# A change to a kernel

A Trainium2 kernel in raw Bass. Each change is traced through the code before it is run; then its result is given, and at the end why.

## The inputs

From the reference program:

~~~python
D_MODEL = 1024
BATCH = 1
SEQ = 1024
DEPTH = 1
DEC_BATCH = 8
DEC_SEQ = 1
PAST_LEN = 8192
PAGE_SIZE = 128
MIX_WIDTH = D_MODEL // 4
N_BRANCH = 4
RWKV_HEAD = 64
RWKV_HEADS = MIX_WIDTH // RWKV_HEAD
RWKV_DECAY_LORA = 32
RWKV_AAA_LORA = 32
RWKV_GATE_LORA = 64
RWKV_PROJ = 3 * MIX_WIDTH + RWKV_DECAY_LORA + RWKV_AAA_LORA + RWKV_GATE_LORA
RWKV_GN_EPS = 64e-5
POOL_WINDOWS = (2, 4, 8, 16)
POOL_GROUPS = 4
POOL_GROUP_WIDTH = MIX_WIDTH // POOL_GROUPS
POOL_HIST = 15
CONV_KERNEL = 31
CONV_HIST = CONV_KERNEL - 1
CONV_LN_EPS = 1e-5
SSM_HEAD_DIM = 64
SSM_HEADS = MIX_WIDTH // SSM_HEAD_DIM
SSM_GROUPS = 2
SSM_STATE = 128
SSM_CONV_KERNEL = 4
SSM_CONV_HIST = SSM_CONV_KERNEL - 1
SSM_CHUNK = 128
SSM_CONV_DIM = MIX_WIDTH + 2 * SSM_GROUPS * SSM_STATE
SSM_PROJ = MIX_WIDTH + SSM_CONV_DIM + SSM_HEADS
OFF_POOL = RWKV_PROJ
OFF_CONV = OFF_POOL + MIX_WIDTH
OFF_SSM = OFF_CONV + 2 * MIX_WIDTH
OFF_GATE = OFF_SSM + SSM_PROJ
IN_PROJ = OFF_GATE + N_BRANCH * D_MODEL
~~~

The reference program's inputs, by name, type and shape:

~~~text
x_prompt: float32 [1, 1024, 1024]
x_sample: float32 [8, 1, 1024]
state_rwkv_shift: float32 [1, 8, 896]
state_rwkv_wkv: float32 [1, 8, 4, 64, 64]
state_pool: float32 [1, 8, 15, 256]
state_conv: float32 [1, 8, 30, 256]
state_ssm_conv: float32 [1, 8, 3, 768]
state_ssm: float32 [1, 8, 4, 64, 128]
norm_mix_g: float32 [1, 1024]
w_in: float32 [1, 1024, 6788]
rwkv_mu: float32 [1, 896]
rwkv_w0: float32 [1, 256]
rwkv_w2: float32 [1, 32, 256]
rwkv_a0: float32 [1, 256]
rwkv_a2: float32 [1, 32, 256]
rwkv_g2: float32 [1, 64, 256]
rwkv_kk: float32 [1, 256]
rwkv_ka: float32 [1, 256]
rwkv_rk: float32 [1, 4, 64]
rwkv_ln_g: float32 [1, 256]
rwkv_ln_b: float32 [1, 256]
pool_w: float32 [1, 4, 64, 64]
pool_scale: float32 [1, 256]
conv_w: float32 [1, 31, 256]
conv_b: float32 [1, 256]
conv_ln_g: float32 [1, 256]
conv_ln_b: float32 [1, 256]
ssm_conv_w: float32 [1, 4, 768]
ssm_conv_b: float32 [1, 768]
ssm_dt_bias: float32 [1, 4]
ssm_a_log: float32 [1, 4]
ssm_d: float32 [1, 4]
ssm_norm_g: float32 [1, 256]
w_branch: float32 [1, 4, 256, 1024]
w_out: float32 [1, 1024, 1024]
norm_ffn_g: float32 [1, 1024]
moe_router_group_w: float32 [1, 1024, 4]
moe_router_group_b: float32 [1, 4]
moe_router_expert_w: float32 [1, 1024, 16]
moe_router_expert_b: float32 [1, 16]
moe_w_gate: float32 [1, 16, 1024, 256]
moe_w_up: float32 [1, 16, 1024, 256]
moe_w_down: float32 [1, 16, 256, 1024]
final_norm_g: float32 [1024]
~~~

## The kernel

This version passes the check below. Parts that the changes do not touch are left out, as marked.

~~~python
from contextlib import ExitStack
import numpy as np
import concourse.bass as bass
from concourse import mybir
F32 = mybir.dt.float32
I32 = mybir.dt.int32
ALU = mybir.AluOpType
ACT = mybir.ActivationFunctionType
AX = mybir.AxisListType.X
P = 128
D = 1024
TP = 1024
NSMP = 8
T = TP + NSMP
KT = D // P
NCH = 3
CW = T // NCH
PAD = 30
PW = PAD + T
HD = 64
RC = 64
SC = 128
NITER = TP // SC
CONVK = 31
SSMK = 4
POOLH = 15
NE = 16
NG = 4
HID = 256
BR = 4
DECAY_SCALE = float(np.exp(-0.5))
S_POOL, S_CA, S_CG, S_Z, S_XBC, S_R, S_K, S_V, S_LORA = 0, 2, 4, 6, 8, 14, 16, 18, 20
NSLOT = 21
O_POOL, O_RWKV, O_CONV, O_SSM = 0, 2, 4, 6
N_GATE0 = NSLOT
# ... lines 36 to 43 stand in the diff
GUC = 4
S = P // NS
# ... lines 46 to 55 left out
    _n += _w
NVEC = _n
# ... lines 58 to 64 stand in the diff
NCST = _n
NORM_EPS, LN_EPS, GN_EPS = 1e-6, 1e-5, 64e-5
# ... lines 67 to 69 left out
def constants():
    c = np.zeros((P, NCST), np.float32)
    def put(name, a):
        o, w = CST[name]
        c[:a.shape[0], o:o + w] = a.reshape(a.shape[0], w)
# ... lines 75 to 84 left out
    put("tri", (i[:, None] <= i[None, :]).astype(np.float32))
    put("m_strict_incl", np.stack([upper, incl], 1))
# ... lines 87 to 93 stand in the diff
    put("rank4", np.broadcast_to(np.array([4.0, 3.0, 2.0, 1.0]), (P, 4)))
    token = P * np.arange(NTT)[None, :] + i[:, None]
# ... lines 96 to 107 left out
        self.eng, self.sem, self.n = eng, sem, 0
# ... lines 109 to 112 left out
def build(nc, ins, outs):
    ctx = ExitStack()
    with ctx:
        def sb(name, shape):
            return ctx.enter_context(nc.sbuf_tensor(name, shape, F32))
        sems = {}
        def sem(name):
            if name not in sems:
# ... lines 121 to 126 stand in the diff
        cst = sb("cst", [P, NCST])
        wring = sb("wring", [P, 2, KT, P])
        arena = sb("arena", [P, NSLOT * PW + KT * T + 4 * TP])
        HO = NSLOT * PW
        PR = arena[:, 0:HO].rearrange("p (s w) -> p s w", s=NSLOT)
        H = arena[:, HO:HO + KT * T].rearrange("p (k t) -> p k t", k=KT)
        lora_w = sb("lora_w", [P, 2 * P])
        pool_w = sb("pool_w", [P, 2, P])
        w_dt = sb("w_dt", [P, KT, 32])
        pool_tail = sb("pool_tail", [P, 2, POOLH])
        pool_h = sb("pool_h", [P, 2, NSMP, 16])
        conv_h = sb("conv_h", [P, 2, NSMP, CONVK])
        ssm_h = sb("ssm_h", [P, 6, NSMP, SSMK])
        shift_in = sb("shift_in", [P, 7, NSMP])
        shift_out = sb("shift_out", [P, 7, 1 + NSMP])
        stage = sb("stage", [P, 3, CW])
        kk, bb = (arena[:, HO + KT * T + o:HO + KT * T + o + 2 * TP].rearrange("p (a t) -> p a t", a=2) for o in (0, 2 * TP))
        pc = sb("pc", [P, 2, TP // RC])
        dt_t = sb("dt_t", [P, 9, 4])
        da_t = sb("da_t", [P, 9, 4])
# ... lines 147 to 153 stand in the diff
        idx = ctx.enter_context(nc.sbuf_tensor("idx", [P, 2 * STEPS], I32))
        exps = ctx.enter_context(nc.sbuf_tensor("exps", [P, STEPS, 2, NS], I32))
        ps = ctx.enter_context(nc.psum_tensor("ps", [P, 8, 512], F32))
        def carve(start, *shape):
            n = int(np.prod(shape))
            assert start + n <= SCRW, (start, shape)
            a = scr[:, start:start + n]
            if len(shape) == 1:
                return a
            names = "abcd"[:len(shape)]
            return a.rearrange(f"p ({' '.join(names)}) -> p {' '.join(names)}",
                               **{k: v for k, v in zip(names, shape)})
        def v(name, j=0, w=1):
            o = VEC[name][0] + j
            return vec[:, o:o + w]
        def cc(name, j=0, w=None):
            o, full = CST[name]
            return cst[:, o + j:o + (j + w if w else full)]
        ident, ones, bones, tri = cc("ident"), cc("ones"), cc("bones"), cc("tri")
        def chunk(c):
            return slice(c * CW, (c + 1) * CW)
        def row(slot, a=0, b=T):
            return PR[:, slot, PAD + a:PAD + b]
        def rows(slot, n, a=0, b=T):
            return PR[:, slot:slot + n, PAD + a:PAD + b]
        def ps3(b, w=CW):
            return ps[:, b:b + 3, 0:w]
        def as3(ap):
            return ap.rearrange("p (c w) -> p c w", c=NCH)
        x_t = carve(0, KT, T)
        X_PARTS = ((0, 1), (1, 2), (2, 4), (4, 6), (6, 8))
        STG = stage[:, :, :].rearrange("p a b -> p (a b)")
        RS0 = STG
# ... lines 187 to 199 stand in the diff
        KR = carve(0, 4, 2, P)
        BT, KTB, VV = carve(1024, 4, P), carve(1536, 4, P), carve(2048, 4, P)
        NL, NLB, X1, TT, U = (carve(2560 + 512 * j, 4, P) for j in range(5))
        BM, MK = carve(5120, 4, 2, P), carve(6144, 4, 2, P)
# ... lines 204 to 206 left out
        XC = carve(9480, 6, SC)
# ... lines 208 to 212 left out
        DAI, DTI, AT, TE, DEC = (smallv2[:, 4 * j:4 * j + 4] for j in range(5))
        V1, V2, V3, V4, V5 = (carve(2 * j * T, 2, T) for j in range(5))
        block = ctx.enter_context(nc.Block())
        def bc(ap, shape):
            return ap.to_broadcast(shape)
        def mid(ap, n):
            return ap.unsqueeze(1).to_broadcast([ap.shape[0], n, ap.shape[1]])
        def last(ap, n):
            return ap.unsqueeze(len(ap.shape)).to_broadcast(list(ap.shape) + [n])
        PRF = arena
        GB = [PRF[:, S_XBC * PW:S_XBC * PW + BR * T].rearrange("p (b t) -> p b t", b=BR), carve(4 * T, BR, T)]
        GP = carve(8 * T, 2, CW)
# ... lines 225 to 237 left out
        OH = carve(RO + 621, 2, NTT * NE)
# ... lines 239 to 242 left out
        POSE = carve(_o + 48, NTT * NE)
# ... lines 244 to 261 left out
        YG = [[arena[:, o:o + D] for o in ((8 * PW + NTT * D + (2 * n + c) * D) if 2 * n + c < 16 else (2 * n + c - 16) * D
# ... lines 263 to 281 left out
                sp.wait_ge(sem("dense"), 6 * j - 3)
                load(2 * j, 0)
                sp.wait_ge(sem("dense"), 6 * j)
                load(2 * j + 1, 1)
            sp.wait_ge(sem("dense"), 3 * N_BR0)
# ... lines 287 to 351 left out
            sp.wait_ge(sem("small_out"), 16 * NSMALL_OUT)
# ... lines 353 to 355 left out
        def _(pe):
# ... lines 357 to 362 left out
            def half(slot, c, lo, hi, evac, loaded):
                if lo == 0 and evac is not None:
                    pe.wait_ge(sem("evac"), evac)
                if lo == 0 and c == 0:
                    pe.wait_ge(sem(f"w_in{slot}"), loaded)
                for k in range(lo, hi):
                    mm = pe.matmul(ps[:, c, 0:CW], wring[:, slot, k, :], H[:, k, chunk(c)], start=k == 0, stop=k == KT - 1)
                if hi == KT:
                    mm.then_inc(sem("dense"), 1)
# ... lines 372 to 383 left out
                        mm.then_inc(sem("dense"), 1)
# ... lines 385 to 389 left out
                        mm.then_inc(sem("dense"), 1)
# ... lines 391 to 400 left out
                        pe.wait_ge(sem("evac"), c + 1)
                    mm = pe.matmul(ps[:, c, 0:CW], wring[:, 0, k, :], H[:, k, chunk(c)], start=k == 0, stop=k == KT - 1)
                    if k == KT - 1:
                        mm.then_inc(sem("dense"), 1)
# ... lines 405 to 430 left out
                            mm.then_inc(sem("dt_mm"), 1)
            early = [(NSLOT + g, c) for g in range(G_PRE) for c in range(NCH)]
            def early_gates(k):
                for _ in range(k):
                    n, c = early.pop(0)
                    half(n % 2, c, 0, KT, 3 * n + c - 2, 16 * (n // 2 + 1))
            pe.wait_ge(sem("lora_ev"), 4)
            for t in range(2):
# ... lines 439 to 441 left out
                if t == 1:
                    pe.wait_ge(sem("rw_pre"), 1)
# ... lines 444 to 500 stand in the diff
                    for q in range(4):
                        mm = pe.matmul(ps[:, 3, q * P:(q + 1) * P], KR[:, q, 0, :], BT[:, q, :], start=True, stop=True)
                    mm.then_inc(sem("prod"), 1)
# ... lines 504 to 507 left out
                        mm.then_inc(sem("prod"), 1)
# ... lines 509 to 586 left out
                    for hh in range(4):
                        g, o = hh // 2, 64 * (hh % 2)
                        pe.matmul(ps[o:o + 64, 7, g * P:(g + 1) * P], XDT[:, g, o:o + 64], EE[:, hh, :], start=True, stop=False)
                        mm = pe.matmul(ps[o:o + 64, 7, g * P:(g + 1) * P], HT[:, g, o:o + 64], EA[:, hh, :], start=False, stop=True)
                    mm.then_inc(sem("sy"), 1)
# ... lines 592 to 598 stand in the diff
            pe.wait_ge(sem("evac"), 3 * (NSLOT + g0))
            def late_gates(g):
                n = NSLOT + g
                pe.wait_ge(sem(f"w_in{n % 2}"), 16 * (n // 2 + 1))
                for c in range(NCH):
                    m = 3 * (g - g0) + c
                    if m >= 2:
                        pe.wait_ge(sem("evac"), 3 * (NSLOT + g0) + m - 1)
                    for k in range(KT):
# ... lines 608 to 613 stand in the diff
                mm.then_inc(sem("br_sum"), 1)
# ... lines 615 to 790 left out
        def _(act):
# ... lines 792 to 806 left out
                    act.wait_ge(sem("dense"), m + c + 1)
                    act.wait_ge(sem("small_in"), 16 * NSMALL_IN)
                    A(PR[:, bass.ds(n, 1), PAD + c * CW:PAD + (c + 1) * CW], ps[:, c, 0:CW].unsqueeze(1), ACT.Copy
                      ).then_inc(sem("evac"), 1)
            act.wait_ge(sem("evac"), 6)
# ... lines 812 to 824 left out
                act.wait_ge(sem("evac"), 39)
# ... lines 826 to 836 left out
            act.wait_ge(sem("dt_mm"), 4)
            act.wait_ge(sem("c_ready"), 2)
            A(stage[:, :, :], ps3(3), ACT.Copy).then_inc(sem("dt_ev"), 1)
            def gate_tile(g, bank=lambda c: c):
                for c in range(NCH):
# ... lines 842 to 850 stand in the diff
                A(TM[:, t, 0:TP], LL[:, t, 0:TP], ACT.Exp, scale=-DECAY_SCALE).then_inc(sem("dec_act"), 1)
            A(smp[:, 5, :, :], smp[:, 5, :, :], ACT.Exp, scale=-DECAY_SCALE).then_inc(sem("pre_act"), 1)
            for t in range(2):
# ... lines 854 to 875 stand in the diff
                        a = (kk[64 * h:64 * h + 64, :, bass.ds(i * SC, SC)] if w == 0 else
                             PR[64 * h:64 * h + 64, S_R:S_R + 2, bass.ds(i * SC + PAD, SC)])
                        ins_ = A(KR[64 * h:64 * h + 64, :, w, 64 * h:64 * h + 64].rearrange("p (c t) j -> p c t j", c=2),
# ... lines 879 to 895 stand in the diff
                for n, dst in enumerate((VT, BTT, KTT)):
                    act.wait_ge(sem("turned"), 3 * i + n + 1)
                    A(dst.rearrange("p a b -> p (a b)"), ps[:, 3 + n, :], ACT.Copy).then_inc(sem("turn_c"), 1)
# ... lines 899 to 918 left out
                A(ACB.rearrange("p a b -> p (a b)"), ps[:, 3, :], ACT.Copy).then_inc(sem("acb"), 1)
                act.wait_ge(sem("s1"), 4 * i + 4)
                A(BTOK.rearrange("p a b -> p (a b)"), ps[:, 6, 0:2 * P], ACT.Copy).then_inc(sem("btok"), 1)
                act.wait_ge(sem("acb"), i + 1)
                A(EA, ACB, ACT.Exp).then_inc(sem("ea"), 1)
# ... lines 924 to 933 stand in the diff
            act.wait_ge(sem("st_out"), 32)
            for t in range(2):
                A(V5[:, t, :], row(S_Z + t), ACT.Square).then_inc(sem("br_sq"), 1)
# ... lines 937 to 1030 left out
        def _(dve):
            link = Link(dve, sem("dve_self"))
            tt, ts, stt = nc.vector.tensor_tensor, nc.vector.tensor_scalar, nc.vector.scalar_tensor_tensor
            MUL, ADD, SUB, MAX, MIN, EQ = ALU.mult, ALU.add, ALU.subtract, ALU.max, ALU.min, ALU.is_equal
# ... lines 1035 to 1054 left out
                    dve.wait_ge(sem("dense"), 3 * n + c + 1)
                    tt(row(S_R + n, c * CW, (c + 1) * CW), ps[:, b + c, 0:CW], RS0[:, chunk(c)], MUL).then_inc(sem("evac"), 1)
# ... lines 1057 to 1062 left out
                    dve.wait_ge(sem("dense"), 6)
# ... lines 1064 to 1068 left out
            dve.wait_ge(sem("evac"), 21)
# ... lines 1070 to 1108 left out
            for j in range(CONVK):
                for t in range(2):
                    w = v("conv_w", t * CONVK + j)
# ... lines 1112 to 1135 stand in the diff
            tt(dt_t[0:NSMP, 8, :], ps[0:NSMP, 6, 32:36], vec[0:NSMP, VEC["dt_bias"][0]:VEC["dt_bias"][0] + 4], ADD
# ... lines 1137 to 1217 stand in the diff
                nc.vector.tensor_copy(DAI, da_t[:, bass.ds(i, 1), :].rearrange("p a b -> p (a b)"))
                for n in range(4):
                    dve.wait_ge(sem("prod"), 5 * i + 2 + n)
                    m = cc("m_lev1_incl" if n < 2 else "m_strict_incl")
                    dst = (BM, MK)[n // 2][:, 2 * (n % 2):2 * (n % 2) + 2, :, :].rearrange("p a b c -> p a (b c)")
# ... lines 1223 to 1227 left out
                tt(NLB, NL, mid(cc("m_lev_low", 0, P), 4), MUL).then_inc(sem("lev"), 1)
                for l in range(5):
                    dve.wait_ge(sem("du"), 5 * i + l + 1)
                    ins_ = tt(U, U, ps[:, 7, :].rearrange("p (a b) -> p a b", a=4), SUB)
                    if l < 4:
                        dve.wait_ge(sem("inv_mm"), 4 * i + l + 1)
                        tt(TT, TT, ps[:, 3, :].rearrange("p (a b) -> p a b", a=4), SUB)
                        tt(NLB, NL, mid(cc("m_lev_low", (l + 1) * P, P), 4), MUL).then_inc(sem("lev"), 1)
                        for t in range(6):
                            w = v("ssm_w", t * SSMK + l)
                            src = PR[:, S_XBC + t, bass.ds(i * SC + PAD - (SSMK - 1) + l, SC)]
                            ins_ = (ts(XC[:, t, :], src, w, v("ssm_b", t), MUL, ADD) if l == 0 else
# ... lines 1240 to 1242 left out
                        else:
# ... lines 1244 to 1249 stand in the diff
                        ts(XN[:, t, :], ps[:, 4 + t, 0:P], -1.0, None, MUL).then_inc(sem("xn"), 1)
# ... lines 1251 to 1472 left out
        def _(pool):
# ... lines 1474 to 1484 left out
            pool.wait_ge(sem("evac"), 6)
            link(nc.gpsimd.memset(RESET, 1.0))
            nc.gpsimd.memset(RESET[:, 0:TP:RC], 0.0).then_inc(sem("pads"), 1)
            pool.wait_ge(sem("evac"), 27)
# ... lines 1489 to 1520 left out
                        ins_.then_inc(sem("pool_diff"), 1)
                        pool.wait_ge(sem("pool_diff"), t + 1)
            pool.wait_ge(sem("pool_diff"), 2)
            def out(name, src, name_sem="small_out"):
                pool.dma_start(outs[name], src).then_inc(sem(name_sem), 16)
            out("pool_tail", pool_tail[:, :, :], "gate_out0")
            for t in range(2):
                pool.dma_start(outs["pool_h"][:, t], pool_h[:, t, :, 1:]).then_inc(sem(f"gate_out{t + 1}"), 16)
            pool.wait_ge(sem("lerp"), 1)
# ... lines 1530 to 1557 stand in the diff
                        a = (bb[64 * h:64 * h + 64, :, bass.ds(i * SC, SC)] if src is bb else
                             PR[64 * h:64 * h + 64, src:src + 2, bass.ds(i * SC + PAD, SC)])
# ... lines 1560 to 1572 stand in the diff
            pool.wait_ge(sem("ssm_fin"), 2 * NITER + 2)
            out("wkv_p", ST, "st_out")
            out("ssm_p", HT, "st_out")
            pool.wait_ge(sem("small_out"), 16 * NSMALL_OUT)
# ... lines 1577 to 1615 left out
SPECS = [
# ... lines 1617 to 1630 stand in the diff
    def fm(a):
# ... lines 1632 to 1645 left out
    def put(name, a):
        o, w = VEC[name]
        vec[:, o:o + w] = np.broadcast_to(a, (P, w)) if a.ndim == 1 else a.reshape(P, w)
# ... lines 1649 to 1660 left out
    pool_w = np.zeros((P, 2, P), np.float32)
    for g in range(4):
# ... lines 1663 to 1669 stand in the diff
        "lora_w": np.concatenate([A["rwkv_w2"][0], A["rwkv_a2"][0], A["rwkv_g2"][0]], 0), "pool_w": pool_w,
# ... lines 1671 to 1681 left out
def unpack(r):
    def ft(a):
# ... lines 1684 to 1690 stand in the diff
    wkv_p = np.stack([st[h % 2, :, h // 2, h % 2, :].T for h in range(4)])
    ssm_p = r["ssm_p"].reshape(P, 4, HD).transpose(1, 2, 0)
# ... lines 1693 to 1696 left out
    return tuple(np.ascontiguousarray(a) for a in res)
# ... lines 1698 to 1702 left out
    ins = {n: nc.dram_tensor("in_" + n, s, F32, kind="ExternalInput").ap() for n, s in SPECS}
    outs = {n: nc.dram_tensor("out_" + n, s, F32, kind="ExternalOutput").ap() for n, s in OUTS}
# ... lines 1705 to 1707 left out
~~~

## The check

Each version is built for the chip and then run in the instruction-level simulator with its race detector on. The run must end, and the outputs must be finite and agree with the reference within bounds. A version can fail by a data race, a semaphore race, a deadlock, NaN or inf, wrong values, a read of memory that it has not written, or a refusal by the build. The simulator fills memory that was never written with NaN and refuses most reads of bytes that still belong to an earlier tile.

## Change 1, to the kernel above

~~~diff
--- before.py
+++ after.py
@@ -36,8 +36,9 @@
 N_BR0 = N_GATE0 + BR * KT
 N_OUT0 = N_BR0 + KT
 N_W = N_OUT0
-G_PRE, G_TURN = 4, 3
-G_POST = BR * KT - G_PRE - G_TURN * NITER
+G_PRE, G_POST = 1, 4
+G_TURNS = [4, 4, 4, 3, 3, 3, 3, 3]
+FILLS = 36
 NTT = (T + P - 1) // P
 HALF = D // 2
 NS = 4
@@ -58,7 +59,7 @@
 CST = {}
 _n = 0
 for _name, _w in [("ident", P), ("ones", P), ("bones", P), ("tri", P), ("m_strict_incl", 2 * P), ("m_lev1_incl", 2 * P),
-                  ("m_lev1_low", P), ("m_lev_low", 5 * P), ("imask", HD), ("rcount", 2 * 16), ("rwin", 2), ("rank4", 4),
+                  ("m_lev1_low", P), ("m_lev_low", 5 * P), ("rcount", 2 * 16), ("rwin", 2), ("rank4", 4),
                   ("valid", NTT), ("tokv", 2 * NTT), ("count", P), ("restart", NE * NTT), ("part", 1), ("pick20", 20), ("pick8", NSMP), ("pick20", 20), ("dummy", STEPS)]:
     CST[_name] = (_n, _w)
     _n += _w
@@ -87,7 +88,6 @@
     put("m_lev1_incl", np.stack([-level_up(1), incl], 1))
     put("m_lev1_low", -level_up(1).T)
     put("m_lev_low", np.stack([level_up(b).T for b in LEVELS], 1))
-    put("imask", np.eye(HD)[i % HD])
     win = np.array([[2, 8], [4, 16]])[i // HD]
     put("rcount", 1.0 / np.minimum(np.arange(16)[None, None, :] + 1, win[:, :, None]))
     put("rwin", 1.0 / win)
@@ -121,6 +121,9 @@
                 sems[name] = ctx.enter_context(nc.semaphore(name))
             return sems[name]
         gate_scratch = nc.dram_tensor("gate_scratch", (P, BR * KT, T), F32, kind="Internal").ap()
+        spill = nc.dram_tensor("spill", (P, 6, T), F32, kind="Internal").ap()
+        smp_t = nc.dram_tensor("smp_t", (6, 2, 2 * NSMP, HD), F32, kind="Internal").ap()
+        xs_t = nc.dram_tensor("xs_t", (2, 2 * NSMP, P), F32, kind="Internal").ap()
         h2_rows = nc.dram_tensor("h2_rows", (T, D), F32, kind="Internal").ap()
         y2_rows = nc.dram_tensor("y2_rows", (2 * T + STEPS * P, D), F32, kind="Internal").ap()
         vec = sb("vec", [P, NVEC])
@@ -147,7 +150,9 @@
         smallv = sb("smallv", [P, 16])
         smallv2 = sb("smallv2", [P, 20])
         dsum = sb("dsum", [P, NSMP])
-        smp = sb("smp", [P, 6, 2, NSMP])
+        smp_x = sb("smp_x", [P, 9, 2, NSMP])
+        XS = smp_x[:, 0:3, :, :].rearrange("p a b c -> p (a b) c")
+        smp = smp_x[:, 3:9, :, :]
         SCRW = 10700
         scr = sb("scr", [P, SCRW])
         tick = sb("tick", [P, 4])
@@ -187,13 +192,16 @@
         SG, AA, LL, TM = carve(0, 2, T), carve(2 * T, 2, T), carve(4 * T, 2, T), carve(6 * T, 2, T)
         PA, PB = carve(8 * T, PW), carve(8 * T + PW, PW)
         RESET = STG[:, 0:TP]
-        SW = carve(0, NSMP, 2, HD)
-        XE = [carve(1024 * (1 + j), NSMP, 2, HD) for j in range(2)]
-        SH = carve(3072, NSMP, 2, P)
-        BE = carve(5120, NSMP, 2, P)
-        W2 = carve(7168, NSMP, 2, P)
-        dsm = carve(9216, 16, 16)
-        XS = carve(9472, 6, NSMP)
+        def spare(start, *shape):
+            n = int(np.prod(shape))
+            assert start + n <= 6 * PW
+            return arena[:, start:start + n].rearrange("p (a b c) -> p a b c", a=shape[0], b=shape[1])
+        SW, W = spare(0, 2, NSMP, HD), spare(1024, 2, NSMP, HD)
+        XB = [spare(2048 + 1024 * j, 2, NSMP, HD) for j in range(4)]
+        W2, SH, BX = spare(0, 2, NSMP, P), spare(2048, 2, NSMP, P), spare(4096, 2, NSMP, P)
+        ROWS_T = pool_w[:, 0, :]
+        w_dt_flat = w_dt[:, :, :].rearrange("p a b -> p (a b)")
+        DT_S, DA_S, DX_S, Y_S, ZS, SA_S = (w_dt_flat[:, 16 * j:16 * j + 16].rearrange("p (a b) -> p a b", a=2) for j in range(6))
         XSS = carve(9520, 6, NSMP)
         XSW = carve(9568, 6, NSMP, SSMK)
         CHW = carve(8 * T + 2 * PW, NSMP, CONVK)
@@ -444,57 +452,39 @@
                 for c in range(NCH):
                     mm = pe.matmul(ps[:, 3 + c, 0:CW], bones, TM[:, t, chunk(c)], start=True, stop=True)
                 mm.then_inc(sem("head_sum"), 1)
-            pe.wait_ge(sem("pool_diff"), 2)
-            for t in range(2):
-                pe.wait_ge(sem("evac"), 3 * NSLOT) if t == 0 else pe.wait_ge(sem("pool_ev"), 1)
-                for c in range(NCH):
-                    mm = pe.matmul(ps[:, c, 0:CW], pool_w[:, t, :], row(S_POOL + t, c * CW, (c + 1) * CW), start=True, stop=True)
-                mm.then_inc(sem("pool_mm"), 1)
             for n in range(9):
                 m = P if n < 8 else NSMP
                 mm = pe.matmul(ps[0:m, 6, 4 * n:4 * n + 4], STG[:, n * P:n * P + m], cc("pick20", 0, 4), start=True, stop=True)
             mm.then_inc(sem("dt_mm"), 1)
-            pe.wait_ge(sem("pool_ev"), 2)
-            early_gates(6)
-            pe.wait_ge(sem("rw_pre"), 2)
-            for n in range(5):
-                pe.wait_ge(sem("x_exp"), n + 1)
-                b = 3 + 2 * (n % 2)
-                if n == 1:
-                    pe.wait_ge(sem("dt_step"), 1)
-                for h in range(2):
-                    mm = pe.matmul(ps[:, b + h, :], bones, XE[n % 2][:, 4 * h:4 * h + 4, :, :].rearrange("p a b c -> p (a b c)"),
-                                   start=True, stop=True)
-                mm.then_inc(sem("x_bc"), 1)
+            early_gates(1)
+            pe.wait_ge(sem("pool_diff"), 2)
+            for t in range(2):
+                pe.wait_ge(sem("rw_pre"), 2) if t == 0 else pe.wait_ge(sem("pool_ev"), 1)
+                for c in range(NCH):
+                    mm = pe.matmul(ps[:, 3 + c, 0:CW], pool_w[:, t, :], row(S_POOL + t, c * CW, (c + 1) * CW), start=True, stop=True)
+                mm.then_inc(sem("pool_mm"), 1)
                 early_gates(1)
+            pe.wait_ge(sem("ssm_h"), 3)
+            pe.wait_ge(sem("pre_act"), 4)
             pe.wait_ge(sem("dt_step"), 3)
-            pe.wait_ge(sem("pool_ev"), 2)
+            pe.transpose(ps[:, 7, 0:P], smp_x[:, 1:9, :, :].rearrange("p a b c -> p (a b c)"), ident)
             for hh in range(4):
                 for q, src in enumerate((dt_t, da_t)):
-                    mm = pe.matmul(ps[:, 7, (q * 4 + hh) * 8:(q * 4 + hh) * 8 + 8], bc(src[0:NSMP, 8, hh:hh + 1], [NSMP, P]),
+                    mm = pe.matmul(ps[:, 7, 256 + (q * 4 + hh) * 8:256 + (q * 4 + hh) * 8 + 8], bc(src[0:NSMP, 8, hh:hh + 1], [NSMP, P]),
                                    ident[0:NSMP, 0:NSMP], start=True, stop=True)
             mm.then_inc(sem("dt_bc"), 1)
-            early_gates(len(early))
-            for n in range(2):
-                pe.wait_ge(sem("bc_exp"), n + 1)
-                if n == 0:
-                    pe.wait_ge(sem("x_use"), 5)
-                    pe.wait_ge(sem("evac"), 3 * (NSLOT + G_PRE))
-                for h in range(4):
-                    mm = pe.matmul(ps[:, h, :], ones, BE[:, 2 * h:2 * h + 2, :, :].rearrange("p a b c -> p (a b c)"),
-                                   start=True, stop=True)
-                mm.then_inc(sem("bc_bc"), 1)
-            pe.wait_ge(sem("pre_done"), 2)
-            for i2 in range(0, NITER // 2):
-                for odd in range(2):
-                    i = 2 * i2 + odd
-                    fill = [(j, c, q) for j in range(G_TURN) for c in range(NCH) for q in range(4)]
+            pe.wait_ge(sem("pre_done"), 1)
+            for i in range(NITER):
+                if True:
+                    g0 = G_PRE + sum(G_TURNS[:i])
+                    fill = [(g0 + j, c, q) for j in range(G_TURNS[i]) for c in range(NCH) for q in range(4)]
+                    n_fill, asked = len(fill), [0]
                     def filler(k):
-                        for _ in range(k):
-                            j, c, q = fill.pop(0)
-                            n = NSLOT + G_PRE + G_TURN * odd + j
-                            half(n % 2, c, 2 * q, 2 * q + 2, 6 * G_TURN * i2 + 3 * n + c - 2,
-                                 16 * (G_TURN * i2 + n // 2 + 1))
+                        asked[0] += k
+                        while fill and n_fill - len(fill) < asked[0] * n_fill // FILLS:
+                            g, c, q = fill.pop(0)
+                            n = NSLOT + g
+                            half(n % 2, c, 2 * q, 2 * q + 2, 3 * n + c - 2, 16 * (n // 2 + 1))
                     pe.wait_ge(sem("kr"), i + 1)
                     pe.wait_ge(sem("bkv"), i + 1)
                     pe.wait_ge(sem("ssm_fin"), 2 * i + 2)
@@ -592,7 +582,7 @@
                     for g in range(2):
                         mm = pe.matmul(ps[:, 3, g * P:(g + 1) * P], BTOK[:, g, :], XTE[:, g, :], start=True, stop=True)
                     mm.then_inc(sem("sh"), 1)
-                    filler(len(fill))
+                    filler(FILLS)
             pe.wait_ge(sem("ssm_fin"), 2 * NITER + 2)
             pe.wait_ge(sem("y_ev"), 4 * NITER + 1)
             g0 = BR * KT - G_POST
@@ -608,6 +598,7 @@
                         mm = pe.matmul(ps[:, 6 + m % 2, 0:CW], wring[:, n % 2, k, :], H[:, k, chunk(c)], start=k == 0,
                                        stop=k == KT - 1)
                     mm.then_inc(sem("dense"), 1)
+            pe.wait_ge(sem("spill_in"), 16)
             for t in range(2):
                 for c in range(NCH):
                     mm = pe.matmul(ps[:, 3 * t + c, 0:CW], bones, row(S_R + t, c * CW, (c + 1) * CW), start=True, stop=True)
@@ -842,9 +833,11 @@
                     act.wait_ge(sem("dense"), 3 * (NSLOT + g) + c + 1)
                     act.wait_ge(sem(f"gate_out{c}"), 16 * (g + 1))
                     A(stage[:, c, :], ps[:, bank(c), 0:CW], ACT.Sigmoid).then_inc(sem("evac"), 1)
-            for t in range(2):
-                act.wait_ge(sem("pool_mm"), t + 1)
-                A(as3(row(S_POOL + t)), ps3(0), ACT.Copy, scale=v("pool_scale", t)).then_inc(sem("pool_ev"), 1)
+            act.wait_ge(sem("ssm_h"), 2)
+            A(XSS, XS, ACT.Sigmoid).then_inc(sem("pre_act"), 1)
+            act.wait_ge(sem("evac"), 3 * NSLOT)
+            A(ZS, PR[:, S_Z:S_Z + 2, PAD + TP:PAD + T], ACT.Sigmoid).then_inc(sem("pre_act"), 1)
+            A(smallv[:, 0:4], v("a_log", 0, 4), ACT.Exp).then_inc(sem("pre_act"), 1)
             for t in range(2):
                 act.wait_ge(sem("c_ready"), t + 1)
                 act.wait_ge(sem("rw_pre"), 2)
@@ -854,22 +847,20 @@
                 act.wait_ge(sem("rw_pre"), t + 3)
                 A(SG[:, t, 0:TP], SG[:, t, 0:TP], ACT.Exp, scale=-DECAY_SCALE).then_inc(sem("dec_act"), 1)
                 A(AA[:, t, 0:TP], LL[:, t, 0:TP], ACT.Exp, scale=DECAY_SCALE).then_inc(sem("dec_act"), 1)
-            act.wait_ge(sem("dt_mm"), 5)
-            gate_tile(0)
             act.wait_ge(sem("dt_step"), 2)
             A(da_t[:, :, :], da_t[:, :, :], ACT.Exp).then_inc(sem("pre_act"), 1)
-            act.wait_ge(sem("pre_act"), 2)
+            act.wait_ge(sem("pre_act"), 5)
             A(da_t[:, :, :], da_t[:, :, :], ACT.Ln, bias=1.0).then_inc(sem("pre_act"), 1)
-            A(smallv[:, 0:4], v("a_log", 0, 4), ACT.Exp).then_inc(sem("pre_act"), 1)
-            act.wait_ge(sem("ssm_h"), 2)
-            A(XSS, XS, ACT.Sigmoid).then_inc(sem("pre_act"), 1)
-            act.wait_ge(sem("evac"), 3 * NSLOT)
-            A(dsm[:, 8:10, 0:8], PR[:, S_Z:S_Z + 2, PAD + TP:PAD + T], ACT.Sigmoid).then_inc(sem("pre_act"), 1)
-            for g in range(1, G_PRE):
-                gate_tile(g)
-            act.wait_ge(sem("dt_step"), 4)
-            A(dsm[:, 2:4, 0:8], dsm[:, 2:4, 0:8], ACT.Exp).then_inc(sem("pre_act"), 1)
-            act.wait_ge(sem("pre_done"), 2)
+            def gate_chunk(g, c):
+                act.wait_ge(sem("dense"), 3 * (NSLOT + g) + c + 1)
+                act.wait_ge(sem(f"gate_out{c}"), 16 * (g + 1))
+                A(stage[:, c, :], ps[:, c, 0:CW], ACT.Sigmoid).then_inc(sem("evac"), 1)
+            act.wait_ge(sem("dt_mm"), 5)
+            for t in range(2):
+                gate_chunk(0, t)
+                act.wait_ge(sem("pool_mm"), t + 1)
+                A(as3(row(S_POOL + t)), ps3(3), ACT.Copy, scale=v("pool_scale", t)).then_inc(sem("pool_ev"), 1)
+            act.wait_ge(sem("pre_done"), 1)
             def spread(i):
                 for w, src in enumerate((kk, PR)):
                     for h in range(2):
@@ -879,17 +870,13 @@
                                  a.rearrange("p t (c j) -> p c t j", c=2), ACT.Copy)
                 ins_.then_inc(sem("kr"), 1)
             def turn(i, more):
-                fill = [(j, c) for j in range(G_TURN) for c in range(NCH)]
-                done = [0]
+                g0 = G_PRE + sum(G_TURNS[:i])
+                fill = [(g0 + j, c) for j in range(G_TURNS[i]) for c in range(NCH)]
+                n_fill, asked = 4 * len(fill), [0]
                 def filler(k):
-                    for _ in range(k):
-                        done[0] += 1
-                        if done[0] % 4:
-                            continue
-                        j, c = fill.pop(0)
-                        act.wait_ge(sem("dense"), 3 * G_TURN * i + 3 * (NSLOT + G_PRE) + 3 * j + c + 1)
-                        act.wait_ge(sem(f"gate_out{c}"), 16 * (G_TURN * i + G_PRE + j + 1))
-                        A(stage[:, c, :], ps[:, c, 0:CW], ACT.Sigmoid).then_inc(sem("evac"), 1)
+                    asked[0] += k
+                    while fill and n_fill // 4 - len(fill) < asked[0] * n_fill // FILLS // 4:
+                        gate_chunk(*fill.pop(0))
                 act.wait_ge(sem("prod"), 5 * i + 1)
                 A(NL.rearrange("p a b -> p (a b)"), ps[:, 3, :], ACT.Copy).then_inc(sem("nl"), 1)
                 filler(3)
@@ -924,10 +911,14 @@
                 act.wait_ge(sem("seg"), i + 1)
                 A(EE, EE, ACT.Exp).then_inc(sem("ea"), 1)
                 A(TE, TE, ACT.Exp).then_inc(sem("ea"), 1)
+                if i == 0:
+                    act.wait_ge(sem("dt_step"), 4)
+                    A(DA_S, DA_S, ACT.Exp).then_inc(sem("pre_act"), 1)
                 if more:
                     spread(i + 1)
-                filler(12 * G_TURN - done[0])
+                filler(FILLS)
             spread(0)
+            gate_chunk(0, 2)
             for i in range(0, NITER - 1):
                 turn(i, True)
             turn(NITER - 1, False)
@@ -1112,24 +1103,21 @@
                     src, dst = PR[:, S_CA + t, j:j + TP], row(S_CG + t, 0, TP)
                     ins_ = ts(dst, src, w, v("conv_b", t), MUL, ADD) if j == 0 else stt(dst, src, w, dst, MUL, ADD)
                 link(ins_)
+            dve.wait_ge(sem("evac"), 3 * NSLOT)
+            dve.wait_ge(sem("pool_diff"), 2)
+            nc.vector.tensor_copy(ssm_h[:, :, :, SSMK - 1], rows(S_XBC, 6, TP, T)).then_inc(sem("ssm_h"), 1)
+            dve.wait_ge(sem("ssm_h"), 1)
+            link(tt(XSW, ssm_h[:, :, :, :], v("ssm_w", 0, 24).rearrange("p (a b) -> p a b", a=6).unsqueeze(2).to_broadcast([P, 6, NSMP, SSMK]), MUL))
+            link(nc.vector.tensor_reduce(XS, XSW, AX, ADD))
+            tt(XS, XS, last(v("ssm_b", 0, 6), NSMP), ADD).then_inc(sem("ssm_h"), 1)
             dve.wait_ge(sem("c_out"), 16)
             for t in range(2):
                 dve.wait_ge(sem("head_sum"), t + 3)
                 tt(as3(row(S_CA + t)), ps3(3), as3(row(S_V + t)), MUL).then_inc(sem("rw_pre"), 1)
             for t in range(2):
                 tt(SG[:, t, 0:TP], LL[:, t, 0:TP], SG[:, t, 0:TP], SUB).then_inc(sem("rw_pre"), 1)
-            for t in range(2):
-                dve.wait_ge(sem("dec_act"), t + 1)
-                tt(row(S_R + t, 0, TP), row(S_R + t, 0, TP), TM[:, t, 0:TP], MUL)
-                nc.vector.tensor_copy(pc[:, t, :], TM[:, t, RC - 1:TP:RC])
-            for t in range(2):
-                dve.wait_ge(sem("dec_act"), 2 * t + 3)
-                tt(kk[:, t, :], kk[:, t, :], SG[:, t, 0:TP], MUL)
-                dve.wait_ge(sem("dec_act"), 2 * t + 4)
-                tt(bb[:, t, :], bb[:, t, :], AA[:, t, 0:TP], MUL)
-                tt(row(S_K + t, 0, TP), row(S_K + t, 0, TP), AA[:, t, 0:TP], MUL).then_inc(sem("rw_pre"), 1)
-            dve.wait_ge(sem("rw_pre"), 6)
-            dve.wait_ge(sem("pool_diff"), 2)
+            dve.wait_ge(sem("pre_act"), 1)
+            tt(XS, XS, XSS, MUL).then_inc(sem("ssm_h"), 1)
             link(nc.vector.memset(dt_t[:, :, :], 0.0))
             dve.wait_ge(sem("dt_mm"), 5)
             tt(dt_t[:, 0:8, :], ps[:, 6, 0:32].rearrange("p (a b) -> p a b", a=8), mid(v("dt_bias", 0, 4), 8), ADD)
@@ -1137,81 +1125,85 @@
                ).then_inc(sem("dt_step"), 1)
             dve.wait_ge(sem("dt_step"), 1)
             stt(da_t[:, :, :], dt_t[:, :, :], -1.0, dt_t[:, :, :], MUL, MIN).then_inc(sem("dt_step"), 1)
-            nc.vector.tensor_copy(ssm_h[:, :, :, SSMK - 1], rows(S_XBC, 6, TP, T)).then_inc(sem("ssm_h"), 1)
-            dve.wait_ge(sem("ssm_h"), 1)
-            link(tt(XSW, ssm_h[:, :, :, :], v("ssm_w", 0, 24).rearrange("p (a b) -> p a b", a=6).unsqueeze(2).to_broadcast([P, 6, NSMP, SSMK]), MUL))
-            link(nc.vector.tensor_reduce(XS, XSW, AX, ADD))
-            tt(XS, XS, last(v("ssm_b", 0, 6), NSMP), ADD).then_inc(sem("ssm_h"), 1)
-            dve.wait_ge(sem("pre_act"), 1)
-            im = cc("imask").unsqueeze(1).unsqueeze(1).to_broadcast([P, NSMP, 2, HD])
-            def by_b(a):
-                return a.rearrange("p t b -> p b t")
-            def x_exp(n):
-                if n >= 2:
-                    dve.wait_ge(sem("x_bc"), n - 1)
-                tt(XE[n % 2], last(by_b(smp[:, (3, 5, 4, 1, 0)[n], :, :]), HD), im, MUL).then_inc(sem("x_exp"), 1)
-            def x_bc(n):
-                dve.wait_ge(sem("x_bc"), n + 1)
-                b = 3 + 2 * (n % 2)
-                return ps[:, b:b + 2, :].rearrange("p a (b c d) -> p (a b) c d", b=4, c=2)
-            W = W2[:, 0:4, :, :].rearrange("p a b (c d) -> p (a b c) d", c=2).rearrange("p (a b) d -> p a b d", b=2)
-            sa_s = dsm[:, 10, :].rearrange("p (a b) -> p a b", b=2)
-            dve.wait_ge(sem("states_in"), 32)
-            x_exp(0)
-            x_exp(1)
-            link(tt(W, SW, x_bc(0), MUL))
-            nc.vector.tensor_reduce(sa_s, W, AX, ADD).then_inc(sem("x_use"), 1)
-            x_exp(2)
-            tt(SW, SW, x_bc(1), MUL).then_inc(sem("x_use"), 1)
-            x_exp(3)
-            dve.wait_ge(sem("x_use"), 2)
-            link(tt(W, x_bc(2), last(sa_s, HD), MUL))
-            tt(SW, SW, W, SUB).then_inc(sem("x_use"), 1)
-            x_exp(4)
-            dve.wait_ge(sem("x_use"), 3)
-            link(tt(W, x_bc(3), last(by_b(smp[:, 2, :, :]), HD), MUL))
-            tt(SW, SW, W, ADD).then_inc(sem("x_use"), 1)
-            dve.wait_ge(sem("x_use"), 4)
-            tt(W, SW, x_bc(4), MUL).then_inc(sem("x_use"), 1)
-            dve.wait_ge(sem("x_use"), 5)
-            link(nc.vector.tensor_reduce(by_b(rows(S_R, 2, TP, T)), W, AX, ADD))
-            dve.wait_ge(sem("pre_act"), 5)
-            link(tt(XS, XS, XSS, MUL))
-            idn = ident.unsqueeze(1).unsqueeze(1).to_broadcast([P, NSMP, 2, P])
-            tt(BE, last(by_b(XS[:, 2:4, :]), P), idn, MUL).then_inc(sem("bc_exp"), 1)
-            dve.wait_ge(sem("pre_act"), 3)
+            for t in range(2):
+                dve.wait_ge(sem("dec_act"), t + 1)
+                tt(row(S_R + t, 0, TP), row(S_R + t, 0, TP), TM[:, t, 0:TP], MUL)
+                nc.vector.tensor_copy(pc[:, t, :], TM[:, t, RC - 1:TP:RC])
+            for t in range(2):
+                dve.wait_ge(sem("dec_act"), 2 * t + 3)
+                tt(kk[:, t, :], kk[:, t, :], SG[:, t, 0:TP], MUL)
+                dve.wait_ge(sem("dec_act"), 2 * t + 4)
+                tt(bb[:, t, :], bb[:, t, :], AA[:, t, 0:TP], MUL)
+                tt(row(S_K + t, 0, TP), row(S_K + t, 0, TP), AA[:, t, 0:TP], MUL).then_inc(sem("rw_pre"), 1)
+            dve.wait_ge(sem("pre_act"), 6)
             link(stt(dt_t[:, :, :], dt_t[:, :, :], 0.0, da_t[:, :, :], MAX, ADD))
-            dve.wait_ge(sem("pre_act"), 4)
             stt(da_t[:, :, :], dt_t[:, :, :], -1.0, mid(smallv[:, 0:4], 9), MUL, MUL).then_inc(sem("dt_step"), 1)
-            dve.wait_ge(sem("dt_bc"), 1)
-            for q in range(2):
-                for h in range(2):
-                    src = ps[64 * h:64 * h + 64, 7, 32 * q:32 * q + 32].rearrange("p (g h b) -> p h g b", g=2, h=2)[:, h, :, :]
-                    ins_ = nc.vector.tensor_copy(dsm[64 * h:64 * h + 64, 2 * q:2 * q + 2, 0:8], src)
-            ins_.then_inc(sem("dt_step"), 1)
-            dve.wait_ge(sem("dt_step"), 4)
-            link(tt(dsm[:, 4:6, 0:8], dsm[:, 0:2, 0:8], XS[:, 0:2, :], MUL))
-            dve.wait_ge(sem("pre_act"), 7)
-            link(tt(SH, SH, last(by_b(dsm[:, 2:4, 0:8]), P), MUL))
-            dve.wait_ge(sem("bc_bc"), 1)
-            spread = ps[:, 0:4, :].rearrange("p a (b c d) -> p (a b) c d", b=2, c=2)
-            link(tt(W2, spread, last(by_b(dsm[:, 4:6, 0:8]), P), MUL))
-            tt(BE, last(by_b(XS[:, 4:6, :]), P), idn, MUL).then_inc(sem("bc_exp"), 1)
-            link(tt(SH, SH, W2, ADD))
-            dve.wait_ge(sem("bc_bc"), 2)
-            link(tt(W2, SH, spread, MUL))
-            link(nc.vector.tensor_reduce(by_b(dsm[:, 6:8, 0:8]), W2, AX, ADD))
-            for g in range(2):
-                link(stt(dsm[:, 6 + g, 0:8], XS[:, g, :], v("ssm_d", g), dsm[:, 6 + g, 0:8], MUL, ADD))
-            dve.wait_ge(sem("pre_act"), 6)
-            link(tt(dsm[:, 6:8, 0:8], dsm[:, 6:8, 0:8], rows(S_Z, 2, TP, T), MUL))
-            tt(rows(S_Z, 2, TP, T), dsm[:, 6:8, 0:8], dsm[:, 8:10, 0:8], MUL).then_inc(sem("pre_done"), 1)
-            dve.wait_ge(sem("s_out"), 32)
+            dve.wait_ge(sem("rw_pre"), 6)
             for n, (name, ahead) in enumerate((("ssm_fin", 2), ("y_ev", 1))):
                 nc.vector.memset(scr[:, 1280 * n:1280 * (n + 1)], 0.0).then_inc(sem(name), ahead)
             nc.vector.memset(ST, 0.0).then_inc(sem("st"), 2)
             nc.vector.memset(HT, 0.0).then_inc(sem("pre_done"), 1)
-            dve.wait_ge(sem("pre_done"), 2)
+            dve.wait_ge(sem("dt_bc"), 1)
+            for q, dst in enumerate((DT_S, DA_S)):
+                for h in range(2):
+                    src = ps[64 * h:64 * h + 64, 7, 256 + 32 * q:288 + 32 * q].rearrange("p (g h b) -> p h g b", g=2, h=2)[:, h, :, :]
+                    nc.vector.tensor_copy(dst[64 * h:64 * h + 64, :, :], src)
+            nc.vector.tensor_copy(ROWS_T, ps[:, 7, 0:P]).then_inc(sem("dt_step"), 1)
+            dve.wait_ge(sem("dt_step"), 4)
+            link(tt(DX_S, DT_S, XS[:, 0:2, :], MUL))
+            dve.wait_ge(sem("pre_done"), 1)
+            def sample_step(i, l):
+                if (i, l) == (1, 0):
+                    dve.wait_ge(sem("states_in"), 16)
+                    dve.wait_ge(sem("xb_in"), 16 * 8)
+                    tt(W, SW, XB[0], MUL).then_inc(sem("smp_step"), 1)
+                    dve.wait_ge(sem("smp_step"), 1)
+                elif (i, l) == (1, 1):
+                    link(nc.vector.tensor_reduce(SA_S, W, AX, ADD))
+                elif (i, l) == (1, 2):
+                    link(tt(SW, SW, XB[1], MUL))
+                elif (i, l) == (1, 3):
+                    link(tt(W, XB[2], last(SA_S, HD), MUL))
+                elif (i, l) == (1, 4):
+                    link(tt(SW, SW, W, SUB))
+                elif (i, l) == (2, 0):
+                    tt(W, XB[3], last(smp[:, 2, :, :], HD), MUL).then_inc(sem("smp_step"), 1)
+                    dve.wait_ge(sem("smp_step"), 2)
+                elif (i, l) == (2, 1):
+                    tt(SW, SW, W, ADD).then_inc(sem("smp_step"), 1)
+                    dve.wait_ge(sem("smp_step"), 3)
+                elif (i, l) == (2, 2):
+                    dve.wait_ge(sem("xb_in"), 16 * 10)
+                    link(tt(W, SW, XB[0], MUL))
+                elif (i, l) == (2, 3):
+                    nc.vector.tensor_reduce(rows(S_R, 2, TP, T), W, AX, ADD).then_inc(sem("smp_step"), 1)
+                elif i == 3 and l < 2:
+                    if l == 0:
+                        dve.wait_ge(sem("states_in"), 32)
+                        dve.wait_ge(sem("pre_act"), 7)
+                    link(tt(SH[:, l, :, :], SH[:, l, :, :], last(DA_S[:, l, :], P), MUL))
+                elif i == 3 and l < 4:
+                    if l == 2:
+                        dve.wait_ge(sem("bc_in"), 16)
+                        dve.wait_ge(sem("s_out"), 16)
+                    tt(W2[:, l - 2, :, :], BX[:, l - 2, :, :], last(DX_S[:, l - 2, :], P), MUL).then_inc(sem("smp_step"), 1)
+                    dve.wait_ge(sem("smp_step"), 4 + l - 1)
+                elif i == 4 and l < 2:
+                    tt(SH[:, l, :, :], SH[:, l, :, :], W2[:, l, :, :], ADD).then_inc(sem("smp_step"), 1)
+                    dve.wait_ge(sem("smp_step"), 7 + l)
+                elif i == 5 and l < 2:
+                    if l == 0:
+                        dve.wait_ge(sem("bc_in"), 32)
+                    link(tt(W2[:, l, :, :], SH[:, l, :, :], BX[:, l, :, :], MUL))
+                elif i == 5 and l < 4:
+                    link(nc.vector.tensor_reduce(Y_S[:, l - 2, :], W2[:, l - 2, :, :], AX, ADD))
+                elif i == 5:
+                    for g in range(2):
+                        ins_ = stt(Y_S[:, g, :], XS[:, g, :], v("ssm_d", g), Y_S[:, g, :], MUL, ADD)
+                    link(ins_)
+                    dve.wait_ge(sem("pre_act"), 2)
+                    link(tt(Y_S, Y_S, rows(S_Z, 2, TP, T), MUL))
+                    tt(rows(S_Z, 2, TP, T), Y_S, ZS, MUL).then_inc(sem("smp_step"), 1)
             for i in range(0, NITER):
                 nc.vector.tensor_copy(PCS, pc[:, :, bass.ds(2 * i, 2)])
                 nc.vector.tensor_copy(DTI, dt_t[:, bass.ds(i, 1), :].rearrange("p a b -> p (a b)"))
@@ -1244,6 +1236,7 @@
                             ins_.then_inc(sem("xc_raw"), 1)
                     else:
                         ins_.then_inc(sem("u_done"), 1)
+                    sample_step(i, l)
                 for c2 in range(2):
                     for t in range(2):
                         dve.wait_ge(sem("xx"), 4 * i + 2 * c2 + t + 1)
@@ -1530,28 +1523,14 @@
             out("shift", shift_out[:, :, :])
             pool.wait_ge(sem("c_ready"), 4)
             out("conv_tail", rows(S_CA, 2, TP - CONVK + 1, TP), "c_out")
-            def gate_store(g, base=0):
+            pool.wait_ge(sem("rw_pre"), 2)
+            pool.wait_ge(sem("pool_ev"), 2)
+            pool.dma_start(spill, rows(0, 6)).then_inc(sem("spill_out"), 16)
+            def gate_store(g):
                 for c in range(NCH):
-                    pool.wait_ge(sem("evac"), 3 * base + 3 * (NSLOT + g) + c + 1)
-                    pool.dma_start(gate_scratch[:, bass.ds(base + g, 1), chunk(c)], stage[:, c:c + 1, :]
-                                   ).then_inc(sem(f"gate_out{c}"), 16)
-            gate_store(0)
-            pool.wait_ge(sem("rw_pre"), 6)
-            pool.dma_start(SW, ins["wkv"]).then_inc(sem("states_in"), 16)
-            pool.dma_start(SH, ins["ssm"]).then_inc(sem("states_in"), 16)
-            gate_store(1)
-            pool.wait_ge(sem("ssm_h"), 1)
-            for t in range(2):
-                pool.dma_start(outs["conv_h"][:, t], conv_h[:, t, :, 1:]).then_inc(sem("small_out"), 16)
-            for t in range(6):
-                pool.dma_start(outs["ssm_h"][:, t], ssm_h[:, t, :, 1:]).then_inc(sem("small_out"), 16)
-            out("ssm_tail", rows(S_XBC, 6, TP - SSMK + 1, TP))
-            gate_store(2)
-            gate_store(3)
+                    pool.wait_ge(sem("evac"), 3 * (NSLOT + g) + c + 1)
+                    pool.dma_start(gate_scratch[:, g:g + 1, chunk(c)], stage[:, c:c + 1, :]).then_inc(sem(f"gate_out{c}"), 16)
             pool.wait_ge(sem("pre_done"), 1)
-            out("wkv_s", SW, "s_out")
-            out("ssm_s", SH, "s_out")
-            pool.wait_ge(sem("pre_done"), 2)
             def spread(i):
                 for dst, src in ((BT, bb), (KTB, S_K), (VV, S_V)):
                     for h in range(2):
@@ -1560,13 +1539,66 @@
                         ins_ = nc.gpsimd.tensor_copy(dst[64 * h:64 * h + 64, :, 64 * h:64 * h + 64].rearrange("p (c t) j -> p c t j", c=2),
                                                      a.rearrange("p t (c j) -> p c t j", c=2))
                 ins_.then_inc(sem("bkv"), 1)
+            def spread_sample(n, j):
+                for h in range(2):
+                    pool.dma_start(XB[j][64 * h:64 * h + 64, :, :, :].rearrange("p a b c -> p (a b c)"),
+                                   smp_t[n, h:h + 1, :, :].rearrange("a q d -> a (q d)").to_broadcast([64, 1024])).then_inc(sem("xb_in"), 16)
+            def spread_bc(n):
+                pool.dma_start(BX.rearrange("p a b c -> p (a b c)"),
+                               xs_t[n:n + 1, :, :].rearrange("a q d -> a (q d)").to_broadcast([P, 2048])).then_inc(sem("bc_in"), 16)
+            def sample_first(i):
+                if i == 0:
+                    pool.wait_ge(sem("dt_step"), 4)
+                    pool.dma_start(xs_t.rearrange("a q d -> (a q) d"), ROWS_T[0:32, :]).then_inc(sem("bc_out"), 16)
+                    for n in (3, 5, 4, 1, 0):
+                        pool.dma_start(smp_t[n].rearrange("h q d -> q h d"),
+                                       ROWS_T[32 + 16 * n:48 + 16 * n, :].rearrange("q (h d) -> q h d", h=2)).then_inc(sem("bc_out"), 16)
+                elif i == 1:
+                    pool.wait_ge(sem("smp_step"), 1)
+                    spread_sample(0, 0)
+                elif i == 2:
+                    pool.wait_ge(sem("smp_step"), 4)
+                    out("wkv_s", SW, "s_out")
+                    pool.dma_start(SH, ins["ssm"]).then_inc(sem("states_in"), 16)
+                    spread_bc(0)
+                elif i == 3:
+                    pool.wait_ge(sem("smp_step"), 6)
+                    spread_bc(1)
+                elif i == 4:
+                    pool.wait_ge(sem("smp_step"), 8)
+                    out("ssm_s", SH, "s_out")
+                elif i == 6:
+                    pool.wait_ge(sem("smp_step"), 9)
+                    pool.wait_ge(sem("s_out"), 32)
+                    pool.dma_start(rows(0, 6), spill).then_inc(sem("spill_in"), 16)
+            def sample_second(i):
+                if i == 0:
+                    pool.wait_ge(sem("spill_out"), 16)
+                    pool.wait_ge(sem("bc_out"), 16 * 6)
+                    pool.dma_start(SW, ins["wkv"]).then_inc(sem("states_in"), 16)
+                    for j, n in enumerate((3, 5, 4, 1)):
+                        spread_sample(n, j)
+                elif i == 1:
+                    pool.wait_ge(sem("ssm_h"), 1)
+                    for t in range(2):
+                        pool.dma_start(outs["conv_h"][:, t], conv_h[:, t, :, 1:]).then_inc(sem("small_out"), 16)
+                    out("ssm_tail", rows(S_XBC, 6, TP - SSMK + 1, TP))
+                elif i in (2, 3):
+                    for t in range(3 * (i - 2), 3 * (i - 2) + 3):
+                        pool.dma_start(outs["ssm_h"][:, t], ssm_h[:, t, :, 1:]).then_inc(sem("small_out"), 16)
             def turn(i, more):
-                for j in range(G_TURN):
+                g0 = G_PRE + sum(G_TURNS[:i])
+                for j in range(G_TURNS[i]):
                     if j == 1 and more:
                         pool.wait_ge(sem("turned"), 3 * i + 3)
                         spread(i + 1)
-                    gate_store(G_PRE + j, G_TURN * i)
+                    gate_store(g0 + j)
+                    if j == 1:
+                        sample_first(i)
+                    if j == 2:
+                        sample_second(i)
             spread(0)
+            gate_store(0)
             for i in range(0, NITER - 1):
                 turn(i, True)
             turn(NITER - 1, False)
@@ -1617,14 +1649,14 @@
     ("x_t", (P, KT, T)), ("w_all", (P, N_W, KT * P)), ("vec", (P, NVEC)), ("cst", (P, NCST)), ("lora_w", (P, 2 * P)),
     ("pool_w", (P, 2, P)), ("w_dt", (P, KT, 32)), ("w_r", (P, KT, 32)), ("shift_in", (P, 7, NSMP)),
     ("pool_h", (P, 2, NSMP, POOLH)), ("conv_h", (P, 2, NSMP, CONVK - 1)), ("ssm_h", (P, 6, NSMP, SSMK - 1)),
-    ("wkv", (P, NSMP, 2, HD)), ("ssm", (P, NSMP, 2, P)), ("w_gu", (NE * P, KT * 2 * HID)), ("w_dn", (NE * P, 2 * D)),
+    ("wkv", (P, 2, NSMP, HD)), ("ssm", (P, 2, NSMP, P)), ("w_gu", (NE * P, KT * 2 * HID)), ("w_dn", (NE * P, 2 * D)),
     ("x", (T, D)), ("gains", (P, 2, D)), ("w_out", (P, 2, KT * HALF)),
 ]
 OUTS = [
     ("y", (T, D)), ("shift", (P, 7, 1 + NSMP)), ("pool_tail", (P, 2, POOLH)), ("pool_h", (P, 2, NSMP, POOLH)),
     ("conv_tail", (P, 2, CONVK - 1)), ("conv_h", (P, 2, NSMP, CONVK - 1)), ("ssm_tail", (P, 6, SSMK - 1)),
-    ("ssm_h", (P, 6, NSMP, SSMK - 1)), ("wkv_p", (P, 2, P)), ("wkv_s", (P, NSMP, 2, HD)), ("ssm_p", (P, 2, P)),
-    ("ssm_s", (P, NSMP, 2, P)),
+    ("ssm_h", (P, 6, NSMP, SSMK - 1)), ("wkv_p", (P, 2, P)), ("wkv_s", (P, 2, NSMP, HD)), ("ssm_p", (P, 2, P)),
+    ("ssm_s", (P, 2, NSMP, P)),
 ]
 def pack(I):
     A = {k: np.asarray(x) for k, x in I.items()}
@@ -1663,7 +1695,7 @@
         o = 64 * (g % 2)
         pool_w[o:o + 64, g // 2, o:o + 64] = A["pool_w"][0, g]
     def state(a):
-        return a.reshape(NSMP, 2, 2, HD, -1).transpose(2, 3, 0, 1, 4).reshape(P, NSMP, 2, -1)
+        return a.reshape(NSMP, 2, 2, HD, -1).transpose(2, 3, 1, 0, 4).reshape(P, 2, NSMP, -1)
     gu = np.concatenate([A["moe_w_gate"][0], A["moe_w_up"][0]], 2)
     out = {
         "x_t": fm(x), "w_all": w_all, "vec": vec, "cst": constants(),
@@ -1684,7 +1716,7 @@
         a = np.moveaxis(a, 0, 1)
         return np.moveaxis(a.reshape((-1,) + a.shape[2:]), 0, -1)
     def heads(a):
-        return a.reshape(2, HD, NSMP, 2, -1).transpose(2, 3, 0, 1, 4).reshape(NSMP, 4, HD, -1)
+        return a.reshape(2, HD, 2, NSMP, -1).transpose(3, 2, 0, 1, 4).reshape(NSMP, 4, HD, -1)
     y = r["y"]
     shift = ft(r["shift"])
     st = r["wkv_p"].reshape(2, HD, 2, 2, HD)
~~~

### Trace

1. Hunks in order.
   - Constants: `G_PRE, G_POST = 1, 4`, per-turn `G_TURNS`, `FILLS = 36`; `imask` goes.
   - New DRAM `spill`, `smp_t`, `xs_t`. `smp` becomes a view of `smp_x`, with XS beside it.
   - Sample-state views move from scr into arena slots 0 to 5 (`spare`), `pool_w[:, 0, :]` and `w_dt`.
   - PE: `pool_mm` moves to banks 3 to 5. One transpose and the dt broadcasts use bank 7. `pre_done` is waited at 1, fillers are paced, and there is a `spill_in` wait.
   - ACT: `pre_act` is renumbered and `gate_chunk` added.
   - DVE: the sample work becomes `sample_step` inside the turns; the prelude is reordered.
   - Pool: spill, DRAM round trips, `sample_first` and `sample_second`.
   - Host layouts of wkv and ssm swap two axes.

2. Gate counts. `G_TURNS` sums to 27, and 1 + 27 + 4 = 32 = BR*KT. Gate 0 has n=21 and waits for evac 61, 62, 63 for c=0, 1, 2, each the last evacuation of its bank. Turn 0 takes g=1 to 4, turn 3 g=13 to 15, turn 7 g=25 to 27; late gates start at 28. In a 4-gate turn 48 pieces are released by `asked*48//36`, and `filler(FILLS)` drains the rest. In a 3-gate turn 36 pieces go one per request. ACT's divisor releases whole chunks at the same points. The counts close.

3. `pre_act`. ACT now gives XSS 1, ZS 2, a_log 3, `smp[:, 5]` 4, da_t Exp 5, Ln 6, DA_S 7. Readers: DVE waits 1 before `tt(XS, XS, XSS, MUL)`, PE waits 4 before the transpose, ACT waits 5 before Ln, DVE waits 6 before using da_t and smallv, 7 before `SH * DA_S`, and 2 before Y_S is multiplied by the Z rows and ZS. Each value names its producer.

4. Pool matmul banks. PE waits `rw_pre` 2 before banks 3 to 5, so DVE's CA product has read them. For t=1 it waits `pool_ev` 1. ACT runs gate_chunk(0,0), pool 0, gate_chunk(0,1), pool 1; PE issues gate c=0, pool 0, gate c=1, pool 1, gate c=2. No cycle. ACT's last read of banks 3 to 5 precedes `spread(0)`, whose `kr` PE awaits, so those banks are ordered before turn 0.

5. Transpose layout. `smp_x[:, 1:9]` has 8*2*8 = 128 columns. Rows 0 to 15 are B, 16 to 31 C, and 32+16n holds smp n. `xs_t` takes rows 0 to 31; `smp_t[n]` takes 48+16n-exclusive slices, split by h. XB receives (t, b, d) per half, matching `("wkv", (P, 2, NSMP, HD))`. Host `state` and `heads` are inverses with the swapped axes. Values agree.

6. Reused buffers. ROWS_T overwrites `pool_w[:, 0, :]` after `dt_bc` 1, which PE raises after both pool matmuls. ZS lies in `w_dt`; ACT had waited `dt_mm` 4 earlier. XS no longer lies in scr, and XSW at 9568 overlaps PB, hence the `pool_diff` 2 wait before it. These are covered as far as printed.

7. Spare region: 6*PW = 6372 columns and views end at 6144. The spill waits `rw_pre` 2 and `pool_ev` 2; SW and XB loads wait `spill_out` 16. SH at 2048 replaces XB[0] and XB[1] after `smp_step` 4, raised after the reduce following XB[0]'s last read. BX at 4096 replaces XB[2] and XB[3], last read at step 2. W2 covers SW only after `s_out` 16. Restore waits `smp_step` 9 and `s_out` 32. Readers of the DRAM copies wait `bc_out` 96. Ordered.

8. `smp_step` and deadlock. Increments: (1,0) 1, (2,0) 2, (2,1) 3, (2,3) 4, (3,2) 5, (3,3) 6, (4,0) 7, (4,1) 8, (5,4) 9. DVE's waits `4 + l - 1` give 5 and 6, `7 + l` gives 7 and 8. DVE at (1,0) needs `xb_in` 128, issued at j=2 of turn 0. At (2,2) it needs 160, issued in turn 1 after step 1. At (5,0) it needs `bc_in` 32, issued in turn 3. In turn 2 Pool stalls at j=1 until DVE's fourth level; ACT lacks a store only from gate j=2's successor, in the last quarter of the requests, if the left-out filler calls are spread along the turn. No cycle shows.

9. Bank 7 at the border of turn 0. Who orders its new readers? PE writes `ps[:, 7, 0:P]` and columns 256 to 319, then raises `dt_bc`. DVE reads them with four copies and `tensor_copy(ROWS_T, ps[:, 7, 0:P])`, raising `dt_step` 4. These copies now stand after `memset(HT, 0.0).then_inc(sem("pre_done"), 1)`. Before the change they stood ahead of the second `pre_done`, for which PE waited.

10. PE now passes `pre_done` 1, then `kr` 1, `bkv` 1 and `ssm_fin` 2. `ssm_fin` was raised by 2 on a memset before the copies. `kr` comes from ACT after `pre_done` 1; `bkv` from Pool after `pre_done` 1. ACT waits `dt_step` 4 only at the end of turn 0; Pool waits it in `sample_first(0)` after `spread(0)`. So none of PE's printed waits at turn 0's entry follows DVE's bank 7 reads.

11. When does PE first write bank 7 in turn 0? Product 1 goes to bank 3. Four further products follow; DVE reads each as 2 by 2 by P, that is 512 columns, one full bank. The lines with their banks are left out. Banks 0 to 2 belong to gates and bank 3 holds the NL product, so four distinct banks would be 4 to 7. The `ssm_fin` wait ahead of the products also fits a bank 7 that held the previous turn's `sy` output. If so, PE's fifth product overwrites bank 7 unordered with the DVE copies. If the first bank 7 write were instead the solve product, DVE's `lev` would order it after the copies. By the Trainium skill's PSUM page, a TensorE write and a VectorE read on one bank and quadrant need a semaphore, whatever the columns; short copies give time but no order.

12. Remaining places. DT_S, DA_S and DX_S are ordered by `dt_step` 4 and link. The restore is awaited by PE before `br_sum`; other readers of slots 0 to 5 are left out. Pads of those slots are not restored, yet the printed conv reads them only before the spill.

13. Weighing. Counts, layouts and DRAM trips hold. The weak place is bank 7: the `pre_done` wait that used to follow its reads was lowered to one raised before them. The forecast is an unordered PSUM access at turn 0, uncertain only by the left-out bank numbers.

Verdict before the run: it fails with a data race (chance of passing: 42 in 100).

### Result

The version failed with a data race.

~~~text
PsumBankConflict: PSUM bank conflict (core 0): PE WRITE(ps) and the earlier DVE READ(ps) both use PSUM bank 7, partitions 0-31, and nothing orders them: the earlier instruction is DVE instruction #179 and engine PE is only synchronized with DVE instructions through #174.
Prior Instruction I-13715 : DVE TensorCopy out=[dt.float32@pool_w_set:[[256, 128], [1, 128]]] in=[dt.float32@ps_set+3584:[[4096, 128], [1, 128]]]  update:S[dt_step]++1
Current Instruction I-7603 :  PE Matmult out=[dt.float32@ps_set+3584:[[4096, 128], [1, 256]]] in=[dt.float32@scr_set+512:[[10700, 128], [1, 256]], dt.float32@scr_set+1792:[[10700, 128], [1, 128]]] start_tensor_calc=True stop_tensor_calc=True tile_size=(128, 128) tile_position=(0, 0) 
~~~

## Trying a fix

Steps 9 to 11 found this fault. DVE #179 is the `ROWS_T` copy and #174 the `HT` memset raising `pre_done`; the matmul at +3584 writes bank 7 from `KR` and `KTB`. PE needs `dt_step` 4, which follows all five copies and leaves ACT and Pool unheld.

~~~diff
--- before.py
+++ after.py
@@ -475,4 +475,5 @@
             mm.then_inc(sem("dt_bc"), 1)
             pe.wait_ge(sem("pre_done"), 1)
+            pe.wait_ge(sem("dt_step"), 4)
             for i in range(NITER):
                 if True:
~~~

`dt_step` reaches 4 on the `ROWS_T` copy, after the four other reads of bank 7, so every turn's writes to that bank come later. No cycle arises: DVE needs only `dt_bc`, `pre_act`, `dec_act` and earlier counts, all produced before PE stands at the new wait. The risk left is a second fault that this one hid, such as a left-out reader of slots 0 to 5 that does not follow `spill_in`. Chance of passing: 75 in 100.

The patched version passed the check.

The run confirms the cause: with the added wait the simulator's conflict is gone and no second fault showed, though the patched version was not run on a chip. The patch cures the fault and keeps the whole change. It gives up some overlap: all of turn 0's TensorE work, not only its writes to bank 7, now also waits for the DVE copies. Moving the `HT` memset with its `pre_done` increment behind the copies would also serve, but would hold ACT and Pool.

## Why change 1 failed

The rule comes from the Trainium skill's PSUM page: a TensorE write and a VectorE read of one bank and quadrant need an order.

Before the change, DVE's bank 7 reads stood ahead of the second `pre_done` increment, and PE waited for 2.

A chip has the same missing order. By the PSUM page, overlap raises `PSUM_COLLISION` with wrong data, and a late copy would read products. Whether the timing meets is not run.

The trace in hindsight. Steps 9 to 11 decided it; 10 and 11 hold. Step 9 is false in one point: the `ROWS_T` copy, which the message names, is new with the change, so only the four copies of the dt broadcasts had stood ahead of the second `pre_done`. Step 11 guessed the banks of the left-out products. The message settles that: a `KTB` product of turn 0 writes bank 7, likely the fifth, so the alternative that `lev` orders the first write is closed. Step 8's absence of a cycle rested on left-out filler calls; the patched version, which adds only one wait, ran to its end in the simulator. Step 12's left-out readers of slots 0 to 5 also gave no failure there. Neither is run on a chip.

To carry over. When a prelude is reordered and a counted wait is lowered, list the PSUM accesses that the old count covered and those that the change adds, and check that each is ordered before the next access to that bank and quadrant by another engine.
